# A change to a kernel

A Trainium2 kernel in Tile. Each change is traced through the code before it is run; then its result is given, and at the end why.

## The inputs

From the reference program:

~~~python
D_MODEL = 1024
BATCH = 1
SEQ = 512
DEPTH = 1
GRID_W = 64
CTX_LEN = 256
MIX_W = D_MODEL
S5_W = MIX_W // 2
S5_H = 16
S5_G = S5_W // S5_H
S5_P = 64
HY_W = MIX_W - S5_W
HY_ORDER = 2
HY_SHORT = 3
HF_BANDS = 16
HF_EMB = 2 * HF_BANDS + 1
HF_HID = 64
HF_INNER = 2
HF_DECAY_SLOW = -math.log(1e-2) / 1.5
HF_DECAY_FAST = -math.log(1e-2) / 0.3
PROJ_W = S5_W + (HY_ORDER + 1) * HY_W
PEER_HEADS = 8
PEER_NKEYS = 128
PEER_EXPERTS = PEER_NKEYS * PEER_NKEYS
PEER_DK = 256
PEER_DK_HALF = PEER_DK // 2
PEER_TOPK = 16
PEER_CHUNK = 128
N_MOD = 6
EPS = 1e-6
kernel_name = "hybrid_s5_hyena_peer_dit_block"
_first_inputs = setup_inputs
_narrow_inputs = setup_inputs
~~~

The reference program's inputs, by name, type and shape:

~~~text
x: float32 [1, 512, 1024]
c: float32 [1, 1024]
ctx: float32 [1, 256, 1024]
c_ctx: float32 [1024]
w_ada: float32 [1, 1024, 6144]
b_ada: float32 [1, 6144]
g_norm1: float32 [1, 1024]
g_norm2: float32 [1, 1024]
w_in: float32 [1, 1024, 2048]
b_in: float32 [1, 2048]
s5_a_re: float32 [1, 2, 32, 64]
s5_a_im: float32 [1, 2, 32, 64]
s5_log_step: float32 [1, 2, 32]
s5_b_re: float32 [1, 2, 32, 64, 16]
s5_b_im: float32 [1, 2, 32, 64, 16]
s5_c_re: float32 [1, 2, 32, 16, 64]
s5_c_im: float32 [1, 2, 32, 16, 64]
s5_d: float32 [1, 512]
w_glu: float32 [1, 512, 512]
b_glu: float32 [1, 512]
hy_conv_w: float32 [1, 3, 1536]
hy_conv_b: float32 [1, 1536]
hf_w1: float32 [1, 33, 64]
hf_b1: float32 [1, 64]
hf_wh: float32 [1, 2, 64, 64]
hf_bh: float32 [1, 2, 64]
hf_freq: float32 [1, 64]
hf_wout: float32 [1, 64, 2048]
hf_decay: float32 [1, 2048]
hy_d: float32 [1, 2, 512]
g_out_s5: float32 [1, 512]
g_out_hy: float32 [1, 512]
w_out: float32 [1, 1024, 1024]
peer_wq: float32 [1, 1024, 2048]
peer_k1: float32 [1, 8, 128, 128]
peer_k2: float32 [1, 8, 128, 128]
peer_u: float32 [1, 16384, 1024]
peer_v: float32 [1, 16384, 1024]
g_final: float32 [1024]
~~~

## The kernel

This version passes the check below. Parts that the changes do not touch are left out, as marked.

~~~python
import math
from contextlib import ExitStack, contextmanager
import numpy as np
import concourse.bass as bass
import concourse.tile as tile
from concourse import mybir
from concourse.masks import make_identity
F32 = mybir.dt.float32
F32R = mybir.dt.float32r
I32 = mybir.dt.int32
U32 = mybir.dt.uint32
AF = mybir.ActivationFunctionType
ALU = mybir.AluOpType
AX = mybir.AxisListType
P = 128
D = 1024
L = 512
LC = 256
G5 = 32
T8 = 8
NKX = L // T8
NKC = LC // T8
NK = NKX + NKC
# ... lines 24 to 28 left out
LN2_HI = 0.693359375
LN2_LO = math.log(2.0) - LN2_HI
# ... lines 31 to 36 stand in the diff
SMALLS = (("cc", 16), ("b_ada", 48), ("g1", 8), ("g2", 8), ("b_in", 16), ("conv_w", 36), ("conv_b", 12), ("s5d", 4),
          ("bglu", 4), ("gs5", 4), ("ghy", 4), ("negt", 4), ("a_re", 32), ("a_im", 32), ("lstep", 32))
# ... lines 39 to 54 left out
def _f32(a):
    return np.ascontiguousarray(np.asarray(a, dtype=np.float32))
# ... lines 57 to 61 left out
def constants():
# ... lines 63 to 68 left out
    feats = np.concatenate([t32[:, None], np.cos(ang), -np.sin(ang)], axis=1)[m]
# ... lines 70 to 74 left out
    ph = tt[:, None] * th[None, :]
# ... lines 76 to 78 left out
    pm = m[:, None] * half[None, :]
    cos = np.cos(pm)
    sin = np.sin(pm) * sg[None, : L // 2]
    def rows(a):
# ... lines 83 to 89 stand in the diff
        "trig": np.stack([rows(cos), rows(sin)], axis=1),
    }
def layout(x, c, ctx, c_ctx, w_ada, b_ada, g_norm1, g_norm2, w_in, b_in,
# ... lines 93 to 95 left out
    cc = np.ascontiguousarray
# ... lines 97 to 121 left out
    out["ctxrow"] = cc(np.asarray(ctx)[0])
    out["w_ada"] = cc(np.asarray(w_ada)[0])
    out["w_in"] = kxn(np.asarray(w_in)[0])
    out["bc"] = cc(np.stack([np.asarray(a)[0].transpose(*o).reshape(P, G5 * 16) for a, o in (
# ... lines 126 to 137 stand in the diff
    kk = np.stack([np.asarray(peer_k1)[0], np.asarray(peer_k2)[0]], axis=1)
    out["keysT"] = cc(kk.transpose(3, 0, 1, 2).reshape(P, 16 * P))
    u = np.asarray(peer_u)[0]
    v = np.asarray(peer_v)[0]
    out["uT"] = cc(u.reshape(P, P, D // P, P).transpose(0, 3, 2, 1).reshape(P, P, D))
# ... lines 143 to 150 stand in the diff
    es = ExitStack()
    def dump(name, ap):
# ... lines 153 to 155 left out
    cp = es.enter_context(tc.tile_pool(name="cp", bufs=1))
    def const(name, shape, src, dtype=F32, eng=None):
# ... lines 158 to 160 left out
    ident = cp.tile([P, P], F32, tag="ident", name="ident")
    make_identity(nc, ident)
    ones = cp.tile([P, P], F32, tag="ones", name="ones")
    nc.vector.memset(ones, 1.0)
    epsc = cp.tile([P, 1], F32, tag="epsc", name="epsc")
    nc.vector.memset(epsc, EPS)
# ... lines 167 to 172 stand in the diff
    fi = ExitStack()
# ... lines 174 to 192 stand in the diff
        return fo.tile(shape, dtype, tag="hy", name=name, bufs=3)
# ... lines 194 to 200 stand in the diff
        nc.scalar.activation(hi, raw, AF.Copy)
        (lo_eng or nc.gpsimd).tensor_tensor(lo, raw, hi.bitcast(F32), ALU.subtract)
# ... lines 203 to 208 left out
    def ld(t, src, eng=None):
# ... lines 210 to 219 left out
            tc.add_manual_dep(i, ins.ins.name, NOSYNC, reason="keeps to its phase")
    V = nc.vector
# ... lines 222 to 227 stand in the diff
    at_ = 0
    for nm, n in SMALLS:
        small[nm] = SMALL[:, at_:at_ + n]
        at_ += n
# ... lines 232 to 254 stand in the diff
    sc = cp.tile([P, 8, 2], F32, tag="sc", name="sc")
    A.activation(sc, ccs, AF.Silu)
    mod = cp.tile([P, 48], F32, tag="mod", name="mod")
    modc = cp.tile([P, 16], F32, tag="modc", name="modc")
# ... lines 259 to 261 left out
    def turned(ps_, name):
        rows = b2(name, [P, 512])
        V.tensor_copy(rows[0:98], ps_[0:98])
        pt = psm(name + "T")
        for m in range(4):
            PE.transpose(pt[:, m * 98:(m + 1) * 98], rows[0:98, m * P:(m + 1) * P], ident[0:98, 0:98])
        return pt[:, 0:4 * 98].rearrange("p (m r) -> p r m", r=98)
# ... lines 269 to 275 stand in the diff
    ptv = turned(pm, "modr")
    for n in range(4):
        V.tensor_tensor(mod[:, 4 * n:4 * n + 4], ptv[:, 32 * n], b_ada[:, 4 * n:4 * n + 4], ALU.add)
        V.tensor_tensor(modc[:, 4 * n:4 * n + 4], ptv[:, 32 * n + 1], b_ada[:, 4 * n:4 * n + 4], ALU.add)
# ... lines 280 to 286 left out
    for (nm, src, n) in (("x", I["xrow"], 4), ("c", I["ctxrow"], 2)):
        for t in range(0, n, 2):
            b = hy(f"{nm}row{t}", [P, 2, D])
# ... lines 290 to 296 stand in the diff
        V.tensor_tensor(ssq[:, t:t + 1], s2[:, 0:1], s2[:, 1:2], ALU.add)
        A.activation(rs[:, t:t + 1], ssq[:, t:t + 1], AF.Sqrt, bias=epsc, scale=1.0 / D)
        V.reciprocal(rs[:, t:t + 1], rs[:, t:t + 1])
        V.tensor_scalar(xrows[t], xrows[t], rs[:, t:t + 1], None, ALU.mult)
    def modulated(name, rows, n, scale_c, shift_c, put):
        for k in range(8):
            pp = psm(f"{name}T{k}")
            for t in range(n // P):
                PE.transpose(pp[:, t * P:(t + 1) * P], rows[t][:, k * P:(k + 1) * P], ident)
            hi, lo = put(k)
            A.activation(hi, pp[:, :n], AF.Identity, bias=shift_c[:, k:k + 1], scale=scale_c[:, k:k + 1])
# ... lines 308 to 314 stand in the diff
    cs2 = sm("cs2", [P, 2, 8, LC], F32R, tag="c16")
    chi = [cs2[:, 0, k] for k in range(8)]
    clo = [cs2[:, 1, k] for k in range(8)]
    modulated("c", xrows[4:6], LC, ac, modc, lambda k: (chi[k], clo[k]))
    def inverse_roots(sq_tiles, scale, name, ps_):
        pc_ = ps_(name + "c")
        n = len(sq_tiles)
        for i, s in enumerate(sq_tiles):
            for b in range(4):
                PE.matmul(pc_[:, b:b + 1], s[:, b * P:(b + 1) * P], ones[:, 0:1], start=i == 0 and b == 0, stop=i == n - 1 and b == 3)
        c4 = cp.tile([P, 4], F32, tag="c4", name=name + "4", bufs=2)
        A.activation(c4, pc_[:, 0:4], AF.Sqrt, bias=epsc, scale=scale)
        V.reciprocal(c4, c4)
        pr_ = ps_(name + "r")
        for b in range(4):
            dg = cp.tile([P, P], F32, tag="dg", name=f"{name}d{b}", bufs=2)
            V.tensor_scalar(dg, ident, c4[:, b:b + 1], None, ALU.mult)
            PE.matmul(pr_[:, b * P:(b + 1) * P], ones, dg, start=True, stop=True)
        return pr_
    def reduce_angle(z, new):
        n = new()
        V.tensor_scalar(n, z, 1.0 / TWO_PI, MAGIC, ALU.mult, ALU.add)
        V.tensor_scalar(n, n, MAGIC, None, ALU.subtract)
        r = new()
        V.scalar_tensor_tensor(r, n, -C1, z, ALU.mult, ALU.add)
        V.scalar_tensor_tensor(r, n, -C2, r, ALU.mult, ALU.add)
# ... lines 341 to 402 stand in the diff
                    for m in range(2):
                        PE.matmul(pp, trig[e][:, base + m, kt_ * P:(kt_ + 1) * P], src[:, base + m], start=m == 0, stop=m == 1)
# ... lines 405 to 411 stand in the diff
        eng.tensor_tensor(o, a, b, op)
# ... lines 413 to 422 stand in the diff
        V.tensor_scalar(n, xc_, 1.0 / math.log(2.0), MAGIC, ALU.mult, ALU.add)
        V.tensor_scalar(n, n, MAGIC, None, ALU.subtract)
# ... lines 425 to 433 left out
    def turn(z):
# ... lines 435 to 438 left out
        A.activation(c, c, AF.Sin, bias=halfpi, scale=-1.0)
        return s, c
    step = tq()
    exp_exact(step, lst, G5)
# ... lines 443 to 456 stand in the diff
    tt(PW[1][:, 1, :], mag, sn, ALU.mult)
    def cmul(o, a, b, tmps, add_eng=V):
        t1, t2 = tmps
        tt(t1, a[0], b[0], ALU.mult)
        tt(t2, a[1], b[1], ALU.mult)
        tt(o[0], t1, t2, ALU.subtract, add_eng)
        tt(t1, a[0], b[1], ALU.mult)
        tt(t2, a[1], b[0], ALU.mult)
        tt(o[1], t1, t2, ALU.add, add_eng)
# ... lines 466 to 472 stand in the diff
    zi8 = tq()
    V.tensor_scalar(zi8, zi, 8.0, None, ALU.mult)
    s8, c8 = turn(zi8)
    tt(PW[0][:, 8, :], z8, c8, ALU.mult)
# ... lines 477 to 490 left out
    tt(fi_, fi_, t_, ALU.subtract)
    tt(fi_, fi_, d2, ALU.mult)
    def gh(t):
        return t.rearrange("p (g h) -> p g h", h=16)
# ... lines 495 to 501 stand in the diff
    for e in range(2):
        V.tensor_copy(PB[e][0:64], PW[e][0:64, 7::-1, :])
        V.tensor_copy(PB[e][64:P], PW[e][64:P, 0:8, :])
        V.tensor_scalar(PC[e][0:64], PW[e][0:64, 1:9, :], 1.0 - 2 * e, None, ALU.mult)
        V.tensor_scalar(PC[e][64:P], PW[e][64:P, 8:0:-1, :], 1.0 - 2 * e, None, ALU.mult)
    EB = [sm(f"EB{e}", [P, 8, G5]) for e in range(2)]
    EA = [sm(f"EA{e}", [P, NK // 8, G5]) for e in range(2)]
    for T in (EB, EA):
        V.memset(T[0][:, 0, :], 1.0)
        V.memset(T[1][:, 0, :], 0.0)
# ... lines 512 to 521 stand in the diff
        px = psa(f"px{ct}")
        pc = psa(f"pc{ct}")
# ... lines 524 to 527 left out
        if ct % 2 == 0:
            u2 = hy(f"uP{ct}", [P, 2, T8, NK])
        u = u2[:, ct % 2]
# ... lines 531 to 536 stand in the diff
        return sp_.tile(shape, dtype, tag=tag or name, name=name, bufs=bufs)
    EDGE = sm("EDGE", [P, 2, G5, 16])
    NSL = G5 // GS
    def q2(name, tag="q2", bufs=4):
# ... lines 541 to 547 stand in the diff
    def pw4(t, g0, n):
        return t[:, :, g0:g0 + n].rearrange("p j g -> p g j").unsqueeze(3).broadcast_to((P, n, T8, 16))
    def x4(t, g0, n):
# ... lines 551 to 557 stand in the diff
    def added(s_):
        g0 = s_ * GS
        W = input_rows(s_, "w")
        CM = sl(f"CM{s_}", [P, 2, GS, 2, 16], tag="CM", bufs=1)
        GP.memset(CM, 0.0)
        for d_ in range(2):
            r_ = slice(64 * d_, 64 * d_ + 64)
# ... lines 565 to 567 left out
        for gg in range(GS):
# ... lines 569 to 579 left out
        for q in range(GS // 2):
# ... lines 581 to 584 left out
            src = pv[:, :4 * NK].rearrange("p (r g k) -> p r g k", r=2, g=2)
# ... lines 586 to 590 left out
    def states(s_, VS):
# ... lines 592 to 606 left out
        t1, t2, VP, H = v3(f"rt1{s_}", "rt", 2), v3(f"rt2{s_}", "rt", 2), v3(f"VP{s_}", "VP"), v3(f"H{s_}", "H")
# ... lines 608 to 613 left out
        k0, k1 = NKC - 1, NK - 1
# ... lines 615 to 621 stand in the diff
        return SF
    D2 = dram.tile([512, T8, NKX], F32, name="D2")
    def from_states(s_, SF, yc):
        g0 = s_ * GS
        C = (q2(f"Cr{s_}", "C", 2), q2(f"Ci{s_}", "C", 2))
        t1, t2 = q2(f"ct1{s_}"), q2(f"ct2{s_}")
# ... lines 628 to 635 left out
        py = ps5(f"py{s_}")
        for gg in range(GS):
# ... lines 638 to 642 left out
    YC = []
    for s_ in range(NSL):
        vs = VS
# ... lines 646 to 652 stand in the diff
    V.tensor_tensor(cbq, b_in[:, 4:16], conv_w[:, :, 1], ALU.mult)
    V.tensor_tensor(cbq, cbq, conv_b, ALU.add)
    uw = hy("uw", [P, 2, 2, 512])
    xpm = hy("xpm", [P, 2, 2, 512])
    x2t = hy("x2t", [P, 4, 512])
    pz = None
    for ct in range(12):
        wh, wl = wblock(I["w_in"][4 + ct], f"win{4 + ct}")
# ... lines 661 to 676 stand in the diff
            for e in range(4):
                PE.transpose(pz[:, e * P:(e + 1) * P], uq[:, e * P:(e + 1) * P], ident)
# ... lines 679 to 738 stand in the diff
            nc.sync.dma_start(dbg["y5"][ct * P:(ct + 1) * P], yt)
        A.activation(gy[:, ct], yt, AF.Gelu_apprx_tanh)
# ... lines 741 to 749 stand in the diff
        A.activation(sg, pg, AF.Sigmoid, bias=bglu[:, co:co + 1])
        V.tensor_tensor(s5o[:, co], gy[:, co], sg, ALU.mult)
# ... lines 752 to 763 stand in the diff
        t = g2_(f"cat5{k}", [P, 512])
# ... lines 765 to 824 stand in the diff
    for k in range(4):
# ... lines 826 to 831 stand in the diff
    nb2[0] = 8
    rp = es.enter_context(tc.tile_pool(name="rp", bufs=1, side="right"))
    nb8[0] = 2
    def rt(name, shape, dtype=F32, bufs=1, tag=None):
        return rp.tile(shape, dtype, tag=tag or name, name=name, bufs=bufs)
    x1T = [b8(f"x1T{e}", [P, 4, 512]) for e in range(2)]
    sqs = []
    for dt in range(8):
        wh, wl = wblock(I["w_out"][dt], f"wout{dt}")
        po = psa(f"po{dt}")
        for k in range(8):
            mm3(po, (wh[:, k, :], wl[:, k, :]), (cath[k // 4][:, k % 4], catl[k // 4][:, k % 4]), k == 0, k == 7)
# ... lines 844 to 846 left out
        V.scalar_tensor_tensor(xo, po, mod[:, 16 + dt:17 + dt], xr, ALU.mult, ALU.add)
        if "x1" in dbg:
            nc.sync.dma_start(dbg["x1"][dt * P:(dt + 1) * P], xo)
        s = b2(f"x1sq{dt}", [P, 512])
        A.activation(s, xo, AF.Square)
        sqs.append(s)
    rh = inverse_roots(sqs, 1.0 / D, "rh", ps5)
    X1R = dram.tile([L, D], F32, name="X1R")
    h2h = [rt(f"h2h{e}", [P, 4, 512], F32R) for e in range(2)]
    h2l = [rt(f"h2l{e}", [P, 4, 512], F32R) for e in range(2)]
    hrow = rt("hrow", [P, D])
    phr = [ps5(f"phr{e}") for e in range(2)]
# ... lines 859 to 862 left out
        A.activation(hf, t, AF.Identity, bias=mod[:, 24 + k:25 + k])
# ... lines 864 to 871 left out
    for lt in range(4):
# ... lines 873 to 883 left out
    ps = fr.enter_context(tc.tile_pool(name="psr", bufs=6, space=bass.MemoryType.PSUM))
    def sm(name, shape, dtype=F32, bufs=1, tag=None):
        return qp.tile(shape, dtype, tag=tag or name, name=name, bufs=bufs)
    gate[0] = None
    iota50 = sm("iota50", [P, NCAND])
    GP.iota(iota50, pattern=[[1, NCAND]], base=0, channel_multiplier=0, allow_small_or_imprecise_dtypes=True)
    iotak = sm("iotak", [P, P])
    GP.iota(iotak, pattern=[[1, P]], base=0, channel_multiplier=0, allow_small_or_imprecise_dtypes=True)
# ... lines 892 to 895 left out
    def top16(val, idx, src, n, name):
        V.max(val[:, 0:8], src)
        V.max_index(idx[:, 0:8], val[:, 0:8], src)
        rest = sm(name, [P, 128], tag="rest", bufs=4)[:, :n]
# ... lines 900 to 924 left out
    def pairs(hd, val, idx):
# ... lines 926 to 930 left out
        at = 0
# ... lines 932 to 940 left out
        for lt in range(4):
# ... lines 942 to 944 left out
        for lt in range(4):
# ... lines 946 to 949 left out
    for hd in range(8):
# ... lines 951 to 953 left out
        for e in range(2):
            ct = 2 * hd + e
            wh, wl = wblock(I["w_q"][ct], f"wq{ct}")
            pq = psa(f"pq{ct}")
# ... lines 958 to 964 left out
        for lt in range(4):
# ... lines 966 to 977 left out
    def gathered(s, after=None):
        uvr = rt(f"uvr{s}", [P, 2 * D], tag="uvr", bufs=NUV)
        GP.indirect_dma_start(out=uvr, out_offset=None, in_=I["uv"], in_offset=bass.IndirectOffsetOnAxis(ap=gidx[:, s:s + 1], axis=0))
# ... lines 981 to 1009 left out
    def gates(b_, cols, c0):
        st = sm(f"gst{b_}", [P, P, SG], tag="gst", bufs=2)
        for q in range(SG // 4):
            pg = ps.tile([P, 4, P], F32, tag="pgg", name=f"pgg{b_}_{q}", bufs=2)
# ... lines 1014 to 1044 left out
        for lt in range(4):
# ... lines 1046 to 1048 left out
    for lt in range(1, 4):
# ... lines 1050 to 1054 left out
    mp = ms.enter_context(tc.tile_pool(name="mp", bufs=2))
# ... lines 1056 to 1085 left out
    left = (P - due[1] - N_SLACK) / (R_RUN * NRUN + (P - NRUN))
# ... lines 1087 to 1095 left out
    for e in range(2):
        pgx = psa(f"pgx{e}")
        for k in range(4):
            dg = mp.tile([P, P], F32, tag="dg", name=f"dg{e}{k}")
# ... lines 1100 to 1114 left out
        A.activation(junk, y, AF.Square, accum_out=ssq[:, 0:1])
# ... lines 1116 to 1121 left out
def kernel(**inputs):
# ... lines 1123 to 1128 left out
    arrays, I = {}, {}
    for name, a in lay.items():
        arrays[f"in_{name}_dram"] = a
        I[name] = nc.dram_tensor(f"in_{name}_dram", a.shape, _mybir.dt.from_np(a.dtype), kind="ExternalInput").ap()
# ... lines 1133 to 1137 left out
~~~

## The check

Each version is built for the chip and then run in the instruction-level simulator with its race detector on. The run must end, and the outputs must be finite and agree with the reference within bounds. A version can fail by a data race, a semaphore race, a deadlock, NaN or inf, wrong values, a read of memory that it has not written, or a refusal by the build. The simulator fills memory that was never written with NaN and refuses most reads of bytes that still belong to an earlier tile. Tile gives a tile its slot at its first write; tiles of one tag take their slots in the order in which the code first writes them, while other ready work may be reordered; a deadlock over slots is found when the kernel is built.

## Change 1, to the kernel above

~~~diff
--- before.py
+++ after.py
@@ -31,6 +31,11 @@
 PI_LO = 3.1415925
 NEG = -3.0e38
 NB8 = 3
+NB2 = 4
+NHP = 3
+NSF = 1
+NW = 2
+NFF8 = 2
 NG2 = 4
 NF2 = 5
 GS = 4
@@ -83,7 +88,7 @@
         r = a.shape[0] // P
         return _f32(a.reshape(r, P, -1).transpose(1, 0, 2))
     return {
-        "featsT": _f32(feats.T),
+        "featsT": _f32(np.concatenate([feats.T[:, 0:L // 2], np.zeros((31, L // 2)), feats.T[:, L // 2:]], axis=0)),
         "negt": _f32(-t32[m].reshape(4, P).T),
         "fwd": np.stack([rows(mp), rows(mm)], axis=1),
         "inv": np.stack([rows(mp.T / L), rows(mm.T / L)], axis=1),
@@ -126,12 +131,14 @@
         (s5_b_re, (0, 2, 1, 3)), (s5_b_im, (0, 2, 1, 3)), (s5_c_re, (0, 3, 1, 2)), (s5_c_im, (0, 3, 1, 2)))], axis=1))
     out["w_glu"] = kxn(np.asarray(w_glu)[0])
     w1 = np.asarray(hf_w1)[0]
-    out["hf_small"] = cc(np.concatenate([
+    hfs = np.concatenate([
         np.concatenate([w1, np.zeros((64 - w1.shape[0], 64), w1.dtype)], axis=0),
         np.asarray(hf_wh)[0].transpose(1, 0, 2).reshape(64, 128),
-        np.stack([np.asarray(hf_b1)[0], np.asarray(hf_bh)[0, 0], np.asarray(hf_bh)[0, 1], np.asarray(hf_freq)[0]], axis=1)], axis=1))
-    out["hf_wout"] = cc(np.asarray(hf_wout)[0])
-    out["hf_decay"] = cc(np.asarray(hf_decay)[0][None])
+        np.stack([np.asarray(hf_b1)[0], np.asarray(hf_bh)[0, 0], np.asarray(hf_bh)[0, 1], np.asarray(hf_freq)[0]], axis=1)], axis=1)
+    out["hf_small"] = cc(np.concatenate([hfs, hfs], axis=0))
+    wo = np.asarray(hf_wout)[0].reshape(64, 4, 512).transpose(1, 0, 2)
+    out["hf_wout"] = cc(np.concatenate([wo, wo], axis=1))
+    out["hf_decay"] = cc(np.asarray(hf_decay)[0].reshape(4, 512))
     out["hy_d"] = cc(np.asarray(hy_d)[0].reshape(1, -1))
     out["w_out"] = kxn(np.asarray(w_out)[0])
     out["w_q"] = kxn(np.asarray(peer_wq)[0])
@@ -143,8 +150,6 @@
     out["uv"] = np.concatenate([u, v], axis=1)
     out["g_final"] = cc(np.asarray(g_final)[None])
     return out
-class Front:
-    pass
 def build(tc, I, out, dbg=None, stop=None):
     nc = tc.nc
     dbg = dbg or {}
@@ -167,6 +172,7 @@
     halfpi = cp.tile([P, 1], F32, tag="halfpi", name="halfpi")
     nc.vector.memset(halfpi, math.pi / 2)
     wp = es.enter_context(tc.tile_pool(name="wp", bufs=2, side="right"))
+    NRAW = 3
     pap = es.enter_context(tc.tile_pool(name="pap", bufs=2, space=bass.MemoryType.PSUM))
     fs = ExitStack()
     fo = fs.enter_context(tc.tile_pool(name="fo", bufs=1))
@@ -174,19 +180,19 @@
     cur = [fi.enter_context(tc.tile_pool(name="fp", bufs=1))]
     ps = fs.enter_context(tc.tile_pool(name="ps", bufs=6, space=bass.MemoryType.PSUM))
     def psm(name):
-        return ps.tile([P, 512], F32, tag="pm", name=name, bufs=3)
+        return ps.tile([P, 512], F32, tag="pm", name=name, bufs=2)
     def ps5(name):
         return ps.tile([P, 512], F32, tag="p5", name=name, bufs=3)
     def psa(name):
         return pap.tile([P, 512], F32, tag="pa", name=name)
     nb8 = [NB8]
-    nb2 = [2]
-    def xc(name, shape, dtype=F32):
-        return fo.tile(shape, dtype, tag="xc", name=name, bufs=4)
+    nb2 = [NB2]
+    def xa(name, shape, dtype=F32):
+        return fo.tile(shape, dtype, tag="xa", name=name, bufs=2)
+    def xb(name, shape, dtype=F32):
+        return fo.tile(shape, dtype, tag="xb", name=name, bufs=2)
     def b8(name, shape, dtype=F32):
         return cur[0].tile(shape, dtype, tag="b8", name=name, bufs=nb8[0])
-    def b4(name, shape, dtype=F32):
-        return cur[0].tile(shape, dtype, tag="b4", name=name, bufs=6)
     def b2(name, shape, dtype=F32):
         return cur[0].tile(shape, dtype, tag="b2", name=name, bufs=nb2[0])
     def hy(name, shape, dtype=F32):
@@ -194,7 +200,7 @@
     def sm(name, shape, dtype=F32, bufs=1, tag=None):
         return cur[0].tile(shape, dtype, tag=tag or name, name=name, bufs=bufs)
     def wblock(src, name, lo_eng=None):
-        raw = wp.tile([P, D], F32, tag="wraw", name=name + "r")
+        raw = wp.tile([P, D], F32, tag="wraw", name=name + "r", bufs=NRAW)
         ld(raw, src)
         hi = wp.tile([P, D], F32R, tag="wh", name=name + "h")
         lo = wp.tile([P, D], F32R, tag="wl", name=name + "l")
@@ -222,6 +228,20 @@
     A = nc.scalar
     GP = nc.gpsimd
     PE = nc.tensor
+    ff = ExitStack()
+    fpool = ff.enter_context(tc.tile_pool(name="ff", bufs=1))
+    def fs_(name, shape, dtype=F32, bufs=1, tag=None):
+        return fpool.tile(shape, dtype, tag=tag or name, name=name, bufs=bufs)
+    def f8(name, shape):
+        return fs_(name, shape, tag="f8", bufs=NFF8)
+    def f2(name, shape):
+        return fs_(name, shape, tag="f2", bufs=NF2)
+    def f1(name, shape):
+        return fs_(name, shape, tag="f1", bufs=4)
+    feats = fs_("feats", [97, 256], tag="hid")
+    nc.sync.dma_start(feats, I["featsT"])
+    hfs = fs_("hfs", [P, 196])
+    nc.sync.dma_start(hfs, I["hf_small"])
     SMALL = cp.tile([P, sum(n for _, n in SMALLS)], F32, tag="small", name="small")
     nc.sync.dma_start(SMALL, I["small"])
     small = {}
@@ -232,23 +252,9 @@
     b_ada, g1, g2, b_in, conv_b = (small[n] for n in ("b_ada", "g1", "g2", "b_in", "conv_b"))
     s5d, bglu, gs5, ghy, negt = (small[n] for n in ("s5d", "bglu", "gs5", "ghy", "negt"))
     are, aim, lst = (small[n] for n in ("a_re", "a_im", "lstep"))
-    ff = ExitStack()
-    fpool = ff.enter_context(tc.tile_pool(name="ff", bufs=1))
-    def fs_(name, shape, dtype=F32, bufs=1, tag=None):
-        return fpool.tile(shape, dtype, tag=tag or name, name=name, bufs=bufs)
-    def f8(name, shape):
-        return fs_(name, shape, tag="f8", bufs=3)
-    def f2(name, shape):
-        return fs_(name, shape, tag="f2", bufs=NF2)
-    feats = fs_("feats", [33, 512], tag="hid")
-    nc.sync.dma_start(feats, I["featsT"])
-    hfs = fs_("hfs", [64, 196])
-    nc.sync.dma_start(hfs, I["hf_small"])
     ccs = small["cc"].rearrange("p (k t) -> p k t", t=2)
     conv_w = small["conv_w"].rearrange("p (n t) -> p n t", t=3)
-    def t5(name):
-        return sm(name, [P, 512], tag="t5", bufs=4)
-    bre, bim = t5("b_re"), t5("b_im")
+    bre, bim = fs_("b_re", [P, 512]), fs_("b_im", [P, 512])
     cre = sm("cre", [P, 2, 512])
     nc.scalar.dma_start(bre, I["bc"][:, 0])
     nc.scalar.dma_start(bim, I["bc"][:, 1])
@@ -269,7 +275,7 @@
     pm = psm("pmod")
     V.memset(pm, 0.0)
     for k in range(8):
-        wa = (hy if 4 <= k < 7 else xc)(f"wa{k}", [P, 2048])
+        wa = (xa, xb, hy)[(0, 0, 1, 1, 2, 2, 2, 0)[k]](f"wa{k}", [P, 2048])
         nc.sync.dma_start(wa, I["w_ada"][k * P:(k + 1) * P, 0:2048])
         columns_of(pm, wa, k, 2)
     nc.scalar.dma_start(cre, I["bc"][:, 2:4])
@@ -290,7 +296,7 @@
             nc.sync.dma_start(b, src[t * P:(t + 2) * P].rearrange("(t p) d -> p t d", p=P))
             xrows += [b[:, 0], b[:, 1]]
     for t in range(6):
-        jk = [sm(f"jk{t}{e}", [P, 512], tag="hpq", bufs=3) for e in range(2)]
+        jk = [sm(f"jk{t}{e}", [P, 512], tag="hpq", bufs=NHP) for e in range(2)]
         s2 = sm(f"s2{t}", [P, 2], tag="s2", bufs=2)
         for e in range(2):
             A.activation(jk[e], xrows[t][:, e * 512:(e + 1) * 512], AF.Square, accum_out=s2[:, e:e + 1])
@@ -308,7 +314,7 @@
             t = b2(f"{name}t{k}", [P, 512])[:, :n]
             V.tensor_scalar(t, pp[:, :n], scale_c[:, k:k + 1], shift_c[:, k:k + 1], ALU.mult, ALU.add)
             GP.tensor_tensor(lo, t, hi.bitcast(F32), ALU.subtract)
-    xs = [xc(f"xs{e}", [P, 4, 512], F32R) for e in range(4)]
+    xs = [(xa, xb)[e // 2](f"xs{e}", [P, 4, 512], F32R) for e in range(4)]
     xhi = [xs[k // 4][:, k % 4] for k in range(8)]
     xlo = [xs[2 + k // 4][:, k % 4] for k in range(8)]
     modulated("x", xrows[0:4], L, ax, mod, lambda k: (xhi[k], xlo[k]))
@@ -341,62 +347,62 @@
         V.tensor_scalar(r, r, PI_LO, -PI_LO, ALU.min, ALU.max)
         return r
     KD = dram.tile([2, 4, P, 2, 512], F32, name="KD")
-    fw1, fwh, fb = hfs[0:33, 0:64], hfs[:, 64:192].rearrange("p (e n) -> p e n", e=2), hfs[:, 192:196]
+    halves = (slice(0, 64), slice(64, P))
+    rows4 = fs_("rows4", [4, 512])
+    GP.dma_start(rows4, I["hf_decay"])
+    trig = [fs_(f"trig{e}", [P, 4, 256]) for e in range(2)]
+    wos = []
+    for n in range(4):
+        wo = fs_(f"hwo{n}", [P, 512], tag="hwo", bufs=2)
+        (GP if n < 2 else nc.sync).dma_start(wo, I["hf_wout"][n])
+        wos.append(wo)
+        if n < 2:
+            GP.dma_start(trig[n], I["trig"][:, n])
     hid = feats
     for i in range(3):
-        ph = ps5(f"ph{i}")[:64, :]
-        PE.matmul(ph, fw1 if i == 0 else fwh[:, i - 1, :], hid, start=True, stop=True)
-        za = f2(f"hza{i}", [64, 512])
-        V.tensor_scalar(za, ph, fb[:, i:i + 1], fb[:, 3:4], ALU.add, ALU.mult)
-        cnt = [0]
-        def new():
-            cnt[0] += 1
-            return f2(f"hr{i}_{cnt[0]}", [64, 512])
-        rr = reduce_angle(za, new)
-        hid = fs_(f"hid{i}", [64, 512], tag="hid")
+        ph = ps5(f"ph{i}")[:, 0:256]
+        n = 33 if i == 0 else 64
+        c0 = 64 * i
+        for h in halves:
+            r_ = slice(h.start, h.start + n)
+            PE.matmul(ph[h], hfs[r_, c0:c0 + 64], hid[r_], start=True, stop=True, tile_position=(h.start, h.start))
+        za = f1(f"hza{i}", [P, 256])
+        V.tensor_scalar(za, ph, hfs[:, 192 + i:193 + i], hfs[:, 195:196], ALU.add, ALU.mult)
+        rr = reduce_angle(za, lambda: f1("hr", [P, 256]))
+        hid = fs_(f"hid{i}", [P, 256], tag="hid")
         A.activation(hid, rr, AF.Sin)
-    trig = [fs_(f"trig{e}", [P, 4, 256]) for e in range(2)]
-    for e in range(2):
-        GP.dma_start(trig[e], I["trig"][:, e])
     for o in range(2):
         hfb = [f8(f"hfb{o}{d_}", [P, 4, 512]) for d_ in range(2)]
+        sqs = []
         for d_ in range(2):
-            col = slice((2 * o + d_) * 512, (2 * o + d_ + 1) * 512)
-            wo = fs_(f"hwo{o}{d_}", [64, 512], tag="hwo", bufs=2)
-            GP.dma_start(wo, I["hf_wout"][:, col])
-            dr = fs_(f"hdr{o}{d_}", [1, 512], tag="hdr", bufs=2)
-            GP.dma_start(dr, I["hf_decay"][:, col])
-            pd = ps5(f"pd{o}{d_}")
-            PE.matmul(pd, ones[0:1, :], dr, start=True, stop=True)
-            dk = fs_(f"hdk{o}{d_}", [P, 512], tag="hdk", bufs=2)
+            n = 2 * o + d_
+            pd = ps5(f"pd{n}")
+            PE.matmul(pd, ident[0:4, n:n + 1].broadcast_to((4, P)), rows4, start=True, stop=True)
+            dk = fs_(f"hdk{n}", [P, 512], tag="hdk", bufs=1)
             A.activation(dk, pd, AF.Abs)
             for lt in range(4):
-                pf = ps5(f"pf{o}{d_}{lt}")
-                PE.matmul(pf, hid[:, lt * P:(lt + 1) * P], wo, start=True, stop=True)
-                de = f2(f"hde{o}{d_}{lt}", [P, 512])
+                pf = ps5(f"pf{n}{lt}")
+                h = halves[lt // 2]
+                PE.matmul(pf, hid[h, (lt % 2) * P:(lt % 2 + 1) * P], wos[n][h], start=True, stop=True, tile_position=(h.start, 0))
+                de = f2(f"hde{n}{lt}", [P, 512])
                 A.activation(de, dk, AF.Exp, scale=negt[:, lt:lt + 1])
                 V.tensor_tensor(hfb[d_][:, lt], pf, de, ALU.mult)
-        sqs = []
-        for lt in range(4):
-            s0 = f2(f"fsq{o}{lt}", [P, 512])
-            s1 = f2(f"fsr{o}{lt}", [P, 512])
-            A.activation(s0, hfb[0][:, lt], AF.Square)
-            A.activation(s1, hfb[1][:, lt], AF.Square)
-            GP.tensor_tensor(s0, s0, s1, ALU.add)
-            sqs.append(s0)
+                s_ = f2(f"fsq{n}{lt}", [P, 512])
+                A.activation(s_, hfb[d_][:, lt], AF.Square)
+                sqs.append(s_)
         rn = f2(f"rn{o}", [P, 512])
         A.activation(rn, inverse_roots(sqs, 1.0, f"rn{o}", ps5), AF.Copy)
         V.memset(hfb[1][0:1, 0, :], 0.0)
-        fa = f8(f"fa{o}", [P, 4, 512])
         for lt in range(4):
-            V.tensor_tensor(hfb[0][:, lt], hfb[0][:, lt], rn, ALU.mult)
-            GP.tensor_tensor(hfb[1][:, lt], hfb[1][:, lt], rn, ALU.mult)
-            V.tensor_tensor(fa[:, lt], hfb[0][:, lt], hfb[1][:, lt], ALU.add)
-            GP.tensor_tensor(hfb[0][:, lt], hfb[0][:, lt], hfb[1][:, lt], ALU.subtract)
-        dh = fs_(f"dh{o}", [1, 512], tag="hdr", bufs=2)
-        GP.dma_start(dh, I["hy_d"][:, o * 512:(o + 1) * 512])
-        V.tensor_tensor(fa[0:1, 0, :], fa[0:1, 0, :], dh, ALU.add)
-        for (src, e) in ((fa, 0), (hfb[0], 1)):
+            a, b = hfb[0][:, lt], hfb[1][:, lt]
+            V.tensor_tensor(a, a, rn, ALU.mult)
+            (GP if lt % 2 else V).tensor_tensor(b, b, rn, ALU.mult)
+            GP.tensor_tensor(a, a, b, ALU.subtract)
+            V.scalar_tensor_tensor(b, b, 2.0, a, ALU.mult, ALU.add)
+        dh = fs_(f"dh{o}", [1, 512], tag="dh")
+        nc.sync.dma_start(dh, I["hy_d"][:, o * 512:(o + 1) * 512])
+        V.tensor_tensor(hfb[1][0:1, 0, :], hfb[1][0:1, 0, :], dh, ALU.add)
+        for (src, e) in ((hfb[1], 0), (hfb[0], 1)):
             for kt_ in range(2):
                 pe_, po_ = (ps5(f"pk{n}{o}{e}{kt_}") for n in "eo")
                 for (pp, base) in ((pe_, 0), (po_, 2)):
@@ -405,7 +411,7 @@
                 ev = f2(f"kev{o}{e}{kt_}", [P, 512])
                 A.activation(ev, pe_, AF.Copy)
                 for (kt2, op) in ((kt_, ALU.add), (2 + kt_, ALU.subtract)):
-                    kk = fs_(f"kk{o}{e}{kt2}", [P, 512], tag="kk", bufs=3)
+                    kk = fs_(f"kk{o}{e}{kt2}", [P, 512], tag="kk", bufs=2)
                     V.tensor_tensor(kk, ev, po_, op)
                     nc.sync.dma_start(KD[o, kt2, :, e], kk)
     def tt(o, a, b, op, eng=V):
@@ -413,10 +419,10 @@
     tmpn = [0]
     def tq():
         tmpn[0] += 1
-        return sm(f"tq{tmpn[0]}", [P, G5], tag="tq", bufs=8)
+        return fs_(f"tq{tmpn[0]}", [P, G5], tag="tq", bufs=8)
     def exp_exact(o, x, width):
         tmpn[0] += 1
-        b = t5(f"ex{tmpn[0]}")[:, 0:10 * G5].rearrange("p (k n) -> p k n", k=5)
+        b = f2(f"ex{tmpn[0]}", [P, 512])[:, 0:10 * G5].rearrange("p (k n) -> p k n", k=5)
         xc_, n, r, p_ = (b[:, k, :width] for k in range(4))
         ni_ = b[:, 4, :width].bitcast(I32)
         V.tensor_scalar(xc_, x, -87.0, 88.0, ALU.max, ALU.min)
@@ -443,14 +449,14 @@
     zr, zi = tq(), tq()
     tt(zr, are, step, ALU.mult)
     tt(zi, aim, step, ALU.mult)
-    zz = t5("zz")[:, 0:2 * G5]
+    zz = f2("zz", [P, 512])[:, 0:2 * G5]
     mg = sm("mg", [P, 2 * G5])
     V.tensor_copy(zz[:, 0:G5], zr)
     V.tensor_scalar(zz[:, G5:], zr, 8.0, None, ALU.mult)
     exp_exact(mg, zz, 2 * G5)
     mag, z8 = mg[:, 0:G5], mg[:, G5:]
     sn, cs = turn(zi)
-    PW = [sm(f"PW{e}", [P, 9, G5]) for e in range(2)]
+    PW = [fs_(f"PW{e}", [P, 9, G5]) for e in range(2)]
     V.memset(PW[0][:, 0, :], 1.0)
     V.memset(PW[1][:, 0, :], 0.0)
     tt(PW[0][:, 1, :], mag, cs, ALU.mult)
@@ -466,7 +472,7 @@
     def raised(T, steps):
         for lo_, cnt, by in steps:
             tmpn[0] += 1
-            t = sm(f"cm{tmpn[0]}", [P, 2, 4, G5], tag="cm", bufs=1)
+            t = fs_(f"cm{tmpn[0]}", [P, 2, 4, G5], tag="cm", bufs=1)
             cmul([x[:, lo_ + by:lo_ + by + cnt] for x in T], [x[:, lo_:lo_ + cnt] for x in T],
                  [x[:, by:by + 1].broadcast_to((P, cnt, G5)) for x in T], (t[:, 0, :cnt], t[:, 1, :cnt]))
     raised(PW, ((1, 1, 1), (1, 2, 2), (1, 3, 4)))
@@ -495,7 +501,7 @@
     def bc_h(t):
         return t.unsqueeze(2).broadcast_to((P, G5, 16))
     bb = sm("bb", [P, 2, 512])
-    bt1, bt2 = t5("bt1"), t5("bt2")
+    bt1, bt2 = f2("bt1", [P, 512]), f2("bt2", [P, 512])
     cmul((gh(bb[:, 0]), gh(bb[:, 1])), (bc_h(fr_), bc_h(fi_)), (gh(bre), gh(bim)), (gh(bt1), gh(bt2)))
     PB = [sm(f"PB{e}", [P, T8, G5]) for e in range(2)]
     PC = [sm(f"PC{e}", [P, T8, G5]) for e in range(2)]
@@ -512,10 +518,29 @@
     V.tensor_copy(EB[0][:, 1, :], c8)
     V.tensor_copy(EB[1][:, 1, :], s8)
     raised(EB, ((1, 1, 1), (1, 2, 2), (1, 3, 4)))
-    cm_ = sm("cm_", [P, 2, 4, G5], tag="cm", bufs=1)
+    cm_ = fs_("cm_", [P, 2, 4, G5], tag="cm", bufs=1)
     cmul([x[:, 1, :] for x in EA], [x[:, 4, :] for x in EB], [x[:, 4, :] for x in EB], (cm_[:, 0, 0], cm_[:, 1, 0]))
     raised(EA, ((1, 1, 1), (1, 2, 2), (1, 4, 4), (1, 3, 8)))
     ff.close()
+    rest = [0, None]
+    def more_modulation():
+        h_, k = rest[0] // 8, rest[0] % 8
+        rest[0] += 1
+        if k == 0:
+            rest[1] = ps.tile([P, 512], F32, tag="pq", name=f"pmodr{h_}", bufs=1)
+            V.memset(rest[1], 0.0)
+        pm = rest[1]
+        for e in range(2):
+            wa = wp.tile([P, D], F32, tag="wraw", name=f"wb{h_}_{k}_{e}", bufs=NRAW)
+            c0 = 2048 * (h_ + 1) + D * e
+            nc.sync.dma_start(wa, I["w_ada"][k * P:(k + 1) * P, c0:c0 + D])
+            for n in (2 * e, 2 * e + 1):
+                PE.matmul(pm[32 * n:32 * n + 1], sc[:, k, 0:1], wa[:, (n % 2) * 512:(n % 2 + 1) * 512], start=k == 0, stop=k == 7, tile_position=(0, 32 * n))
+        if k == 7:
+            ptv = turned(pm, f"modr{h_}")
+            for n in range(4):
+                at_ = 16 * (h_ + 1) + 4 * n
+                V.tensor_tensor(mod[:, at_:at_ + 4], ptv[:, 32 * n], b_ada[:, at_:at_ + 4], ALU.add)
     D1 = dram.tile([512, T8, NK], F32, name="D1")
     for ct in range(4):
         wh, wl = wblock(I["w_in"][ct], f"win{ct}")
@@ -531,6 +556,8 @@
         A.activation(u[:, :, NKC:NK].rearrange("p j k -> p k j"), px.rearrange("p (k j) -> p k j", j=T8), AF.Identity, bias=b_in[:, ct:ct + 1])
         A.activation(u[:, :, 0:NKC].rearrange("p j k -> p k j"), pc[:, :LC].rearrange("p (k j) -> p k j", j=T8), AF.Identity, bias=b_in[:, ct:ct + 1])
         nc.scalar.dma_start(D1[ct * P:(ct + 1) * P], u)
+        more_modulation()
+    Ur = sm("Ur", [P, G5, NK], tag="c16")
     fb_ = ExitStack()
     sp_ = fb_.enter_context(tc.tile_pool(name="fb", bufs=1))
     def sl(name, shape, dtype=F32, bufs=1, tag=None):
@@ -541,7 +568,6 @@
         return sl(name, [P, GS, T8, 16], tag=tag, bufs=bufs)
     def v3(name, tag, bufs=1):
         return sl(name, [P, 2, GS, NK], tag=tag, bufs=bufs)
-    Ur = sl("Ur", [P, G5, NK])
     for ct in range(4):
         for j in range(T8):
             nc.sync.dma_start(Ur[16 * j:16 * j + 16, 8 * ct:8 * ct + 8], D1[ct * P:(ct + 1) * P, j, :].rearrange("(g h) k -> h g k", h=16))
@@ -551,7 +577,7 @@
         return t[:, g0:g0 + n, :].unsqueeze(2).broadcast_to((P, n, T8, 16))
     def input_rows(s_, tag):
         g0 = s_ * GS
-        W = (q2(f"WBr{tag}{s_}", "W"), q2(f"WBi{tag}{s_}", "W"))
+        W = (q2(f"WBr{tag}{s_}", "W", NW), q2(f"WBi{tag}{s_}", "W", NW))
         cmul(W, [pw4(x, g0, GS) for x in PB], [x4(gh(bb[:, e]), g0, GS) for e in range(2)],
              (q2(f"wt1{tag}{s_}"), q2(f"wt2{tag}{s_}")), add_eng=GP)
         return W
@@ -615,7 +641,7 @@
         u1, u2 = (q2(f"ru{n}{s_}").rearrange("p g j h -> p (g j h)").rearrange("p (r g k) -> p r g k", r=2, g=GS) for n in range(2))
         tt(u1, H[:, :, :, k0:k1], both(E[:, 0], k0, k1), ALU.mult)
         tt(u2, H[:, :, :, k0:k1], both(E[:, 1], k0, k1), ALU.mult)
-        SF = sl(f"SF{s_}", [P, 2, GS, NKX], tag="SF", bufs=2)
+        SF = sl(f"SF{s_}", [P, 2, GS, NKX], tag="SF", bufs=NSF)
         for (r_, eng, st) in ((slice(0, 64), GP, 1), (slice(64, P), V, -1)):
             tt(SF[r_, 0, :, ::st], u1[r_, 0], u2[r_, 1], ALU.subtract, eng)
             tt(SF[r_, 1, :, ::st], u1[r_, 1], u2[r_, 0], ALU.add, eng)
@@ -646,7 +672,7 @@
         if s_ + 1 < NSL:
             VS = added(s_ + 1)
         if s_ % 2 == 0:
-            YC.append(t5(f"yc{s_}"))
+            YC.append(sl(f"yc{s_}", [P, 512], tag="yc", bufs=4))
         SF = states(s_, vs)
         from_states(s_, SF, YC[-1][:, (s_ % 2) * GS * NKX:(s_ % 2 + 1) * GS * NKX])
     cbq = cp.tile([P, 12], F32, tag="cbq", name="cbq")
@@ -661,16 +687,16 @@
         px = psa(f"px{4 + ct}")
         for k in range(8):
             mm3(px, (wh[:, k, :], wl[:, k, :]), (xhi[k], xlo[k]), k == 0, k == 7)
-        pt_ = sm(f"hp{ct}", [P, 512], tag="hpq", bufs=3)
+        pt_ = sm(f"hp{ct}", [P, 512], tag="hpq", bufs=NHP)
         A.activation(pt_, px, AF.Identity, bias=b_in[:, 4 + ct:5 + ct])
-        q = x2t[:, ct - 8] if ct >= 8 else sm(f"hq{ct}", [P, 512], tag="hpq", bufs=3)
+        q = x2t[:, ct - 8] if ct >= 8 else sm(f"hq{ct}", [P, 512], tag="hpq", bufs=NHP)
         A.activation(q, px, AF.Identity, bias=cbq[:, ct:ct + 1], scale=conv_w[:, ct, 1:2])
         p3 = pt_.rearrange("p (r w) -> p r w", w=64)
         q3 = q.rearrange("p (r w) -> p r w", w=64)
         V.scalar_tensor_tensor(q3[:, :, 1:64], p3[:, :, 0:63], conv_w[:, ct, 0:1], q3[:, :, 1:64], ALU.mult, ALU.add)
         V.scalar_tensor_tensor(q3[:, :, 0:63], p3[:, :, 1:64], conv_w[:, ct, 2:3], q3[:, :, 0:63], ALU.mult, ALU.add)
         if ct < 8:
-            uq = sm(f"uq{ct}", [P, 512], tag="hpq", bufs=3)
+            uq = sm(f"uq{ct}", [P, 512], tag="hpq", bufs=NHP)
             V.tensor_tensor(uq[:, 0:256], q[:, 0:256], q[:, 511:255:-1], ALU.add)
             V.tensor_tensor(uq[:, 256:512], q[:, 0:256], q[:, 511:255:-1], ALU.subtract)
             pz = psm(f"pz{ct}")
@@ -679,60 +705,48 @@
             dst = uw if ct < 4 else xpm
             cs_ = slice((ct % 4) * P, (ct % 4 + 1) * P)
             A.activation(dst[:, :, :, cs_], pz.rearrange("p (a b c) -> p a b c", a=2, b=2), AF.Copy, scale=1.0 if ct < 4 else 0.5)
+        more_modulation()
+    ah = cp.tile([P, 8], F32, tag="ah", name="ah")
+    V.scalar_tensor_tensor(ah, mod[:, 32:40], 1.0, g2, ALU.add, ALU.mult)
     def kernel_rows():
         Z0 = b2("Z0", [P, 512])[0:16]
         GP.dma_start(Z0, EDGE[112:P, 0].rearrange("p g h -> p (g h)"))
         V.tensor_tensor(Z0, Z0, EDGE[0:16, 1].rearrange("p g h -> p (g h)"), ALU.add)
-        kt = sm("KT", [P, G5, T8, 16], tag="c16")
+        kt = [xa(f"KT{e}", [P, G5 // 2, T8, 16]) for e in range(2)]
         for i in range(T8):
-            k_ = (b2(f"kst{i}", [P, G5, 16]) if i % 2 else sm(f"kst{i}", [P, G5, 16], tag="hpq", bufs=3))
+            k_ = b2(f"kst{i}", [P, G5, 16])
             if i > 0:
                 nc.scalar.dma_start(k_[0:16 * i], EDGE[16 * (7 - i):112, 0])
             if i < T8 - 1:
                 nc.scalar.dma_start(k_[16 * (i + 1):P], EDGE[16:16 * (8 - i), 1])
             nc.scalar.dma_start(k_[16 * i:16 * (i + 1)], Z0.rearrange("p (g h) -> p g h", h=16))
-            V.tensor_copy(kt[:, :, i, :], k_)
+            for e in range(2):
+                V.tensor_copy(kt[e][:, :, i, :], k_[:, e * (G5 // 2):(e + 1) * (G5 // 2)])
         return kt
     KT = kernel_rows()
     for ct in range(4):
         py = ps5(f"pk{ct}")
         for gg in range(8):
             g = 8 * ct + gg
-            PE.matmul(py[:, gg * NKX:(gg + 1) * NKX], KT[:, g].rearrange("p i h -> p (i h)"), Ur[:, g, NKC:NK], start=True, stop=True)
+            PE.matmul(py[:, gg * NKX:(gg + 1) * NKX], KT[ct // 2][:, g % 16].rearrange("p i h -> p (i h)"), Ur[:, g, NKC:NK], start=True, stop=True)
         yb = b2(f"yb{ct}", [P, 8, NKX])
         V.tensor_tensor(yb.rearrange("p g k -> p (g k)"), py, YC[ct], ALU.add)
         for i in range(T8):
             nc.scalar.dma_start(D2[P * ct:P * (ct + 1), i, :].rearrange("(g h) k -> h g k", h=16), yb[16 * i:16 * i + 16])
-    for h_ in range(2):
-        pm = psm(f"pmodr{h_}")
-        V.memset(pm, 0.0)
-        for k in range(8):
-            wa = [wp.tile([P, D], F32, tag="wraw", name=f"wb{h_}_{k}_{e}") for e in range(2)]
-            for e in range(2):
-                c0 = 2048 * (h_ + 1) + D * e
-                nc.sync.dma_start(wa[e], I["w_ada"][k * P:(k + 1) * P, c0:c0 + D])
-            for n in range(4):
-                PE.matmul(pm[32 * n:32 * n + 1], sc[:, k, 0:1], wa[n // 2][:, (n % 2) * 512:(n % 2 + 1) * 512], start=k == 0, stop=k == 7, tile_position=(0, 32 * n))
-        ptv = turned(pm, f"modr{h_}")
-        for n in range(4):
-            at_ = 16 * (h_ + 1) + 4 * n
-            V.tensor_tensor(mod[:, at_:at_ + 4], ptv[:, 32 * n], b_ada[:, at_:at_ + 4], ALU.add)
-    ah = cp.tile([P, 8], F32, tag="ah", name="ah")
-    V.scalar_tensor_tensor(ah, mod[:, 32:40], 1.0, g2, ALU.add, ALU.mult)
     fb_.close()
-    fi.close()
-    fi = ExitStack()
-    cur[0] = fi.enter_context(tc.tile_pool(name="fg", bufs=1))
-    nb2[0] = 6
+    fg = ExitStack()
+    gp = fg.enter_context(tc.tile_pool(name="fg", bufs=1))
+    def sg_(name, shape, dtype=F32, bufs=1, tag=None):
+        return gp.tile(shape, dtype, tag=tag or name, name=name, bufs=bufs)
     def g8(name, shape):
-        return sm(name, shape, tag="g8", bufs=2)
+        return sg_(name, shape, tag="g8", bufs=2)
     def g2_(name, shape):
-        return sm(name, shape, tag="g2", bufs=NG2)
+        return sg_(name, shape, tag="g2", bufs=NG2)
     gy = g8("gy", [P, 4, 512])
     for ct in range(4):
-        yt = sm(f"yt{ct}", [P, 512], tag="yu", bufs=2)
+        yt = sg_(f"yt{ct}", [P, 512], tag="yu", bufs=2)
         nc.sync.dma_start(yt, D2[P * ct:P * (ct + 1)].rearrange("c i k -> c (i k)"))
-        ut = sm(f"ut{ct}", [P, 512], tag="yu", bufs=2)
+        ut = sg_(f"ut{ct}", [P, 512], tag="yu", bufs=2)
         nc.sync.dma_start(ut.rearrange("p (j k) -> p j k", k=NKX), D1[P * ct:P * (ct + 1), :, NKC:NK])
         V.scalar_tensor_tensor(yt, ut, s5d[:, ct:ct + 1], yt, ALU.mult, ALU.add)
         if "y5" in dbg:
@@ -741,9 +755,9 @@
     s5o = g8("s5o", [P, 4, 512])
     sqs = []
     for co in range(4):
-        wg = sm(f"wg{co}", [P, 4, P], tag="wg", bufs=2)
+        wg = sg_(f"wg{co}", [P, 4, P], tag="wg", bufs=2)
         nc.sync.dma_start(wg, I["w_glu"][co].rearrange("p (k m) -> p k m", m=P))
-        pg = psm(f"pg{co}")
+        pg = ps5(f"pg{co}")
         for k in range(4):
             PE.matmul(pg, wg[:, k], gy[:, k], start=k == 0, stop=k == 3)
         sg = g2_(f"sg{co}", [P, 512])
@@ -752,12 +766,12 @@
         s = g2_(f"s5sq{co}", [P, 512])
         A.activation(s, s5o[:, co], AF.Square)
         sqs.append(s)
-    r5 = inverse_roots(sqs, 1.0 / 512, "r5", psm)
+    r5 = inverse_roots(sqs, 1.0 / 512, "r5", ps5)
     cath, catl = [None, None], [None, None]
     def cat_put(e, k, t):
         if k == 0:
-            cath[e] = xc(f"cath{e}", [P, 4, 512], F32R)
-            catl[e] = xc(f"catl{e}", [P, 4, 512], F32R)
+            cath[e] = (xa, xb)[e](f"cath{e}", [P, 4, 512], F32R)
+            catl[e] = (xa, xb)[e](f"catl{e}", [P, 4, 512], F32R)
         A.activation(cath[e][:, k], t, AF.Copy)
         GP.tensor_tensor(catl[e][:, k], t, cath[e][:, k].bitcast(F32), ALU.subtract)
     for k in range(4):
@@ -765,60 +779,59 @@
         V.scalar_tensor_tensor(t.rearrange("p (k i) -> p i k", i=T8), s5o[:, k].rearrange("p (i k) -> p i k", i=T8), gs5[:, k:k + 1],
                                r5.rearrange("p (i k) -> p i k", i=T8), ALU.mult, ALU.mult)
         cat_put(0, k, t)
-    fwd_ = b8("fwd", [P, 2, 2, 512])
-    inv_ = b8("inv", [P, 2, 4, 256])
+    fwd_ = xb("fwd", [P, 2, 2, 512])
+    inv_ = xb("inv", [P, 2, 4, 256])
     fwd = [fwd_[:, e] for e in range(2)]
     inv = [inv_[:, e] for e in range(2)]
-    for e in range(2):
-        nc.sync.dma_start(fwd[e], I["fwd"][:, e])
-        nc.sync.dma_start(inv[e], I["inv"][:, e])
-    def spectra(o, zz, use):
+    nc.sync.dma_start(fwd_, I["fwd"])
+    nc.sync.dma_start(inv_, I["inv"])
+    def spectra(o, zz):
+        sps = []
         for kt_ in range(4):
-            pu, pw_ = ((psa, ps5)[kt_ % 2](f"p{n}{o}{kt_}") for n in "uw")
+            K = [sm(f"K{o}{kt_}{e}", [P, 512], tag="hpq", bufs=NHP) for e in range(2)]
+            for e in range(2):
+                nc.sync.dma_start(K[e], KD[o, kt_, :, e])
+            pu, pw_ = (psa(f"p{n}{o}{kt_}") for n in "uw")
             for (pp, e) in ((pu, 0), (pw_, 1)):
                 for m in range(2):
                     PE.matmul(pp, fwd[e][:, m, kt_ * P:(kt_ + 1) * P], zz[:, e, m, :], start=m == 0, stop=m == 1)
-            sp = sm(f"sp{o}{kt_}", [P, 2, 512], tag="sp", bufs=3)
-            K = sm(f"K{o}{kt_}", [P, 2, 512], tag="K", bufs=3)
-            nc.sync.dma_start(K, KD[o, kt_])
+            sp = sm(f"sp{o}{kt_}", [P, 2, 512], tag="sp", bufs=4)
             t1, t2, t3, t4 = (b2(f"spt{o}{kt_}{n}", [P, 512]) for n in range(4))
-            V.tensor_tensor(t1, pu, K[:, 0], ALU.mult)
-            V.tensor_tensor(t2, pw_, K[:, 1], ALU.mult)
+            V.tensor_tensor(t1, pu, K[0], ALU.mult)
+            V.tensor_tensor(t2, pw_, K[1], ALU.mult)
             GP.tensor_tensor(sp[:, 0], t1, t2, ALU.add)
-            V.tensor_tensor(t3, pw_, K[:, 0], ALU.mult)
-            V.tensor_tensor(t4, pu, K[:, 1], ALU.mult)
+            V.tensor_tensor(t3, pw_, K[0], ALU.mult)
+            V.tensor_tensor(t4, pu, K[1], ALU.mult)
             GP.tensor_tensor(sp[:, 1], t3, t4, ALU.subtract)
-            use(kt_, sp)
-    pE = [[(psm, ps5)[e * t](f"pE{e}{t}") for t in range(2)] for e in range(2)]
-    def use1(kt_, sp):
+            sps.append(sp)
+        return sps
+    sps = spectra(0, uw)
+    for t in range(2):
+        pE = [psm(f"pE{e}{t}") for e in range(2)]
         for e in range(2):
-            for t in range(2):
-                PE.matmul(pE[e][t], inv[e][:, kt_, t * P:(t + 1) * P], sp[:, e], start=kt_ == 0, stop=kt_ == 3)
-    spectra(0, uw, use1)
-    uw1 = b8("uw1", [P, 2, 2, 512])
-    for t in range(2):
+            for kt_ in range(4):
+                PE.matmul(pE[e], inv[e][:, kt_, t * P:(t + 1) * P], sps[kt_][:, e], start=kt_ == 0, stop=kt_ == 3)
         for e in range(2):
             t1, t2 = b2(f"z1a{t}{e}", [P, 512]), b2(f"z1b{t}{e}", [P, 512])
-            V.tensor_tensor(t1, pE[0][t], xpm[:, e, t, :], ALU.mult)
-            V.tensor_tensor(t2, pE[1][t], xpm[:, 1 - e, t, :], ALU.mult)
-            GP.tensor_tensor(uw1[:, e, t, :], t1, t2, ALU.add)
-    pY = [(psm if c < 3 else ps5)(f"pY{c}") for c in range(4)]
-    def use2(kt_, sp):
-        for c in range(4):
-            for e in range(2):
-                PE.matmul(pY[c][:, e * 256:(e + 1) * 256], sp[:, e, c * P:(c + 1) * P], inv[e][:, kt_, :], start=kt_ == 0 and e == 0, stop=kt_ == 3 and e == 1)
-    spectra(1, uw1, use2)
+            V.tensor_tensor(t1, pE[0], xpm[:, e, t, :], ALU.mult)
+            V.tensor_tensor(t2, pE[1], xpm[:, 1 - e, t, :], ALU.mult)
+            GP.tensor_tensor(uw[:, e, t, :], t1, t2, ALU.add)
+    sps = spectra(1, uw)
     sqs = []
     for c in range(4):
+        pY = psm(f"pY{c}")
+        for kt_ in range(4):
+            for e in range(2):
+                PE.matmul(pY[:, e * 256:(e + 1) * 256], sps[kt_][:, e, c * P:(c + 1) * P], inv[e][:, kt_, :], start=kt_ == 0 and e == 0, stop=kt_ == 3 and e == 1)
         eo = b2(f"eo{c}", [P, 512])
-        A.activation(eo, pY[c], AF.Copy, scale=0.5)
+        A.activation(eo, pY, AF.Copy, scale=0.5)
         yy = b2(f"yy{c}", [P, 512])
         V.tensor_tensor(yy[:, 0:256], eo[:, 0:256], eo[:, 256:512], ALU.add)
         V.tensor_tensor(yy[:, 511:255:-1], eo[:, 0:256], eo[:, 256:512], ALU.subtract)
         V.tensor_tensor(x2t[:, c], x2t[:, c], yy, ALU.mult)
         if "z" in dbg:
             nc.sync.dma_start(dbg["z"][c * P:(c + 1) * P], x2t[:, c])
-        s = b2(f"zsq{c}", [P, 512])
+        s = sg_(f"zsq{c}", [P, 512], tag="zsq", bufs=4)
         A.activation(s, x2t[:, c], AF.Square)
         sqs.append(s)
     rz = inverse_roots(sqs, 1.0 / 512, "rz", psm)
@@ -826,6 +839,7 @@
         t = b2(f"catz{k}", [P, 512])
         V.scalar_tensor_tensor(t, x2t[:, k], ghy[:, k:k + 1], rz, ALU.mult, ALU.mult)
         cat_put(1, k, t)
+    fg.close()
     fi.close()
     fi = ExitStack()
     cur[0] = fi.enter_context(tc.tile_pool(name="fq", bufs=1))
~~~

### Trace

1. The hunks in order.
 - Constants NB2=4, NHP=3, NSF=1, NW=2, NFF8=2 are added; `NF2 = 5` stays as context.
 - Host arrays: featsT becomes 97x256, `hf_small` is doubled to 128 rows, `hf_wout` becomes (4,128,512), `hf_decay` (4,512).
 - `class Front` goes.
 - PSUM: tag `pm` drops from 3 to 2 buffers, and tag `pq` with 1 is added.
 - `xc` splits into `xa` and `xb`, 2 buffers each; `b4` goes; `wraw` gets 3.
 - Pool `ff` opens earlier; `f8` has 2 buffers, new `f1` has 4, and `t5` goes.
 - `wa`, `xs`, `jk` change tags or constants.
 - The Hyena filter runs on two partition halves, and its squares are collected differently.
 - `tq`, `cm`, `PW`, `bt1`, `zz` move to `ff`.
 - `more_modulation` is interleaved in the projection loops.
 - `Ur` moves to tag `c16`; `W`, `SF`, `yc` get other buffers.
 - `KT` splits in two over `xa`.
 - Pool `fg` opens while `fp` stays open; the spectra are collected in `sps`, and `uw` is rewritten in place.

2. PSUM banks: `pap` 2, `pm` 2, `p5` 3, `pq` 1. The sum is 8, and there are 8 banks of 2 KiB per partition. It fits exactly.

3. Host shapes: 33 + 31 + 33 = 97 rows by 256, matching `feats = fs_("feats", [97, 256], tag="hid")`. `hfs` is 128 x 196 (64 + 128 + 4). Slices `hfs[r_, c0:c0 + 64]` for i=0 take rows 0:33 and 64:97 with columns 0:64; for i=2, rows 0:64 and 64:128 with columns 128:192. Both halves hold the same weights, so the values match.

4. Do the two matmuls of `ph` collide? `PE.matmul(ph[h], ..., tile_position=(h.start, h.start))` writes partitions 0-63 from row tile 0 and 64-127 from row tile 64, in one bank. The Trainium skill's PSUM page carries AWS's warning that different row tiles may not access one bank together, while its measured error is for one bank x quadrant. Quadrants 0-1 and 2-3 are disjoint here, yet nothing but queue order separates the two. It stays open as a possible B.

5. The decay row: `ident[0:4, n:n + 1].broadcast_to((4, P))` is a stationary operand of 4 rows by 128 columns, and its product with `rows4` is row n on every partition. For n = 0..3 that equals the old column slice. Right values.

6. Tag `f1`, 4 buffers: `za`, then `n` and `r` of `reduce_angle`; three are live at once per trip. Tag `hid`, 1 buffer: `hid0` is written after `rr`, which follows the last read of `feats`. No block.

7. Tag `f2`, NF2 = 5 buffers, in the loop over `d_` and `lt`. The code writes, in this order per trip: `de = f2(...)`, then `s_ = f2(f"fsq{n}{lt}", ...)` with `sqs.append(s_)`. For o=0 that is 8 trips and 8 squares. The old code folded each pair with `GP.tensor_tensor(s0, s0, s1, ALU.add)`, so only 4 were kept. How long does each new square live? Its last readers are the matmuls in `inverse_roots(sqs, 1.0, f"rn{o}", ps5)`.
 - Trip 0: `de0` takes slot 0, the multiply releases it, `fsq0` is held.
 - Trips 1 to 3: the same; `fsq0..fsq3` hold 4 slots.
 - Trip 4 (d_=1, lt=0): `de4` takes the fifth slot; after `V.tensor_tensor(hfb[d_][:, lt], pf, de, ALU.mult)` it is released, and `fsq4` takes it. All 5 are held.
 - Trip 5: `de5` needs a slot, so some square must be released.

8. Can the matmul on `fsq0` run early and release it? It is ready as far as its data go, since other ready work may be reordered. Its output is `pc_ = ps_(name + "c")` with `ps_` being `ps5`, so `pc_` has tag `p5` with 3 buffers. Tiles of one tag are first written in code order, and `pf5`, `pf6`, `pf7` come before `pc_` in the code. They can be written without `de`, and then hold all 3 `p5` slots. `pf5` is released only by its multiply with `de5`. So `de5` waits for `fsq0` to be released, `fsq0` for the matmul into `pc_`, `pc_` for a `p5` slot, and that slot for the multiply by `de5`. The cycle closes, on any order that the scheduler may choose.

9. Could another holder of `f2` or `p5` give way? `hdk`, `hwo` and `f8` have tags of their own; `rn` and `kev` come later in `f2` than the squares; `pd1` is read by the `Abs` activation alone and is gone by then. The old peak was 4 sums plus one `s1`, exactly 5, which agrees with the constant 5 in the passing code. Now 5 squares are held when `de5` needs a slot, and 5 slots exist. No line closes this.

10. Remaining places, briefly.
 - `more_modulation` is called 4 + 12 = 16 times: h_=0 then 1, k 0..7; `pq` is released by `turned` before the next memset.
 - `Ur` takes the `c16` slot of `cs2`, 12 KiB in 16 KiB, after the last read of `clo`.
 - `xa` passes from `xs0`, `xs1` to `KT0`, `KT1` and then to `cath[0]`, `catl[0]`; `xb` from `xs2`, `xs3` to `fwd_`, `inv_` and then to `cath[1]`, `catl[1]`.
 - In `kernel_rows`, `Z0` holds one of 4 `b2` slots and three are left for `kst`.
 - `sp` has 4 buffers for 4 held spectra, and the second `spectra` starts only after the last `pE` read.
 - `hpq` has 3 for the two `K` tiles.
 - `hwo` has 2 for four: the DMAs of `wos[2]` and `wos[3]` wait for trips 0-7's matmuls, which do not need them.

11. Weighing: the row-tile question of step 4 is only possible and would need a run, while the slot cycle of steps 7 and 8 is certain and is met when slots are scheduled at build time. The forecast is a deadlock over tags `f2` and `p5`, found by the build.

Verdict before the run: it deadlocks (chance of passing: 4 in 100).

### Result

The version was refused by the build.

~~~text
ValueError: Not enough space for pool "ff" with 62.03125 kb per partition, max_allocated=0 in MemoryType.SB. There was 52.84375 kb per partition left
  Pool allocated at kernel.py:232
  line 1149, in kernel: build(tc, I, o)
  line 1135, in build: es.close()
~~~

## Trying a fix

Pool "ff" asks for 62.03125 KiB; 52.84375 remain. Recounted: f8 16, f2 10, trig 8, b_re/b_im, f1, hwo and kk 4 each, PW 2.25, rows4, hdk and dh 2 each, hid, tq and cm 1 each, hfs 0.78125. The shortage is 9.1875. The change kept `fp` open through the spectra, so `sp`, four buffers of 4 KiB drawn with `sm`, reserves 16 KiB beside "ff". Allocating it in `fg`, where alone it is used, leaves 68.84375. Covering the shortage by lower buffer counts in "ff" alone would take slots from tiles that are really live. Steps 7 and 8 also found a cycle behind this refusal: eight `fsq` squares in five `f2` slots. Nine slots would make 70.03125, still too much, so the second direction's squares are added onto the first's.

~~~diff
--- before.py
+++ after.py
@@ -390,5 +390,8 @@
                 s_ = f2(f"fsq{n}{lt}", [P, 512])
                 A.activation(s_, hfb[d_][:, lt], AF.Square)
-                sqs.append(s_)
+                if d_ == 0:
+                    sqs.append(s_)
+                else:
+                    GP.tensor_tensor(sqs[lt], sqs[lt], s_, ALU.add)
         rn = f2(f"rn{o}", [P, 512])
         A.activation(rn, inverse_roots(sqs, 1.0, f"rn{o}", ps5), AF.Copy)
@@ -796,5 +799,5 @@
                 for m in range(2):
                     PE.matmul(pp, fwd[e][:, m, kt_ * P:(kt_ + 1) * P], zz[:, e, m, :], start=m == 0, stop=m == 1)
-            sp = sm(f"sp{o}{kt_}", [P, 2, 512], tag="sp", bufs=4)
+            sp = sg_(f"sp{o}{kt_}", [P, 2, 512], tag="sp", bufs=4)
             t1, t2, t3, t4 = (b2(f"spt{o}{kt_}{n}", [P, 512]) for n in range(4))
             V.tensor_tensor(t1, pu, K[0], ALU.mult)
~~~

"ff" should fit with 6.8125 KiB spare. `fg` grows from 40 to 56 KiB, still under 68.84375. Four sums stay in `f2`; the fifth slot passes from `de` to `fsq` and returns after the addition, so the cycle opens. Remaining risks are `fb`, whose contents are partly left out, the third `wraw` buffer that stays reserved beside the later pools, and the two row tiles writing one bank. These keep the forecast moderately favourable. Chance of passing: 72 in 100.

The patched version passed the check.

The run confirms that both hunks together build and pass; it was not on a chip. The space refusal is cured. No run tested the `sp` hunk alone, so the cycle of steps 7 to 9 stays an argument. "Nine slots would make 70.03125, still too much" is right as a sum, but nine are not needed: `fsq7` can take `de7`'s slot, so eight suffice, and 68.03125 fits in 68.84375. The patch gives up summing eight separate squares on TensorE and brings back GpSimd additions.

## Why change 1 failed

The rule is that every tag of a pool reserves its room for the pool's whole life, so all pools open together must fit, however late a tag is first written. Before the change `sp` lay in a pool opened after the first `fp` had closed, so it never stood beside `ff`. By the printed hunks `ff` did not grow, being near 62.8 before; `NB2 = 4` and `bufs=NRAW` took 4 KiB each of the room beside it.

On a chip. The build refuses this version, so no program exists and nothing reaches a chip.

The trace in hindsight. No step formed an SBUF total. Step 2 counted PSUM only, and step 10 checked that "`sp` has 4 buffers" suffice without asking which pool holds them while `ff` is open. The printed shapes give about 56 KiB for `fo` (`xa` 16, `xb` 16, `hy` 24), 28 for `wp`, 67.25 for `fp` and 3.5 for `cp`. With `ff` that is about 217, against the roughly 208 KiB usable that the Trainium skill's SBUF page gives.

The cycle of steps 7 to 9 is neither confirmed nor contradicted: the space refusal came first, so step 11's forecast that the build would report a deadlock was wrong. The patched version was built, and it lacks that cycle because it keeps four sums in `f2` and hands each second square's slot back after its addition.

Step 10 is also loose: `wos[2]` waits only for the matmuls of trips 0 to 3, those that read `wos[0]`. Nor does all of the second `spectra` wait for the last `pE` read: its loads of `K` need only `KD` and a free `hpq` slot. Its writes of `sp` do come later, since they need all of `uw`.

To carry over. When a change keeps a pool open longer or moves tags between pools, add up in bytes every pool open at the same time, because a tag first used late still takes room for its pool's whole life.
